# A change to a kernel

A Trainium2 kernel in raw Bass. Each change is traced through the code before it is run; then its result is given, and at the end why.

## The inputs

From the reference program:

~~~python
D_MODEL = 2048
BATCH = 1
SEQ = 256
DEPTH = 2
CHUNK = 64
Q_BLOCK = 128
N_A = DEPTH // 2
N_B = DEPTH - N_A
PLE_DIM = 256
RMS_EPS = 1e-6
NEG_INF = -1e30
SB_HEAD_DIM = 128
SB_HEADS = D_MODEL // SB_HEAD_DIM
SB_WIDTH = SB_HEADS * SB_HEAD_DIM
QK_NOPE_DIM = 128
QK_ROPE_DIM = 64
V_HEAD_DIM = 128
MLA_HEADS = D_MODEL // V_HEAD_DIM
Q_LORA_RANK = D_MODEL // 4
KV_LORA_RANK = D_MODEL // 4
MLA_WIDTH = MLA_HEADS * V_HEAD_DIM
QK_HEAD_DIM = QK_NOPE_DIM + QK_ROPE_DIM
ROPE_THETA = 10000.0
DEPTH_2 = 1
N_META = 16
MIX_WIDTH = D_MODEL
GLA_WIDTH = MIX_WIDTH // 2
POOL_WIDTH = MIX_WIDTH - GLA_WIDTH
GLA_HEADS = 4
GLA_DV = GLA_WIDTH // GLA_HEADS
GLA_DK = GLA_DV // 2
GLA_KW = GLA_HEADS * GLA_DK
GATE_RANK = 16
GATE_TAU = 16.0
POOL_WINDOWS = (2, 4, 8, 16)
POOL_GROUPS = len(POOL_WINDOWS)
POOL_GC = POOL_WIDTH // POOL_GROUPS
D_FF = 4 * D_MODEL
EPS = 1e-6
D_IN = 2 * GLA_KW + 2 * GLA_WIDTH + GATE_RANK + POOL_WIDTH
_drawn_inputs = setup_inputs
def setup_inputs(seed=0):
    out = dict(first_inputs(seed))
    for name, value in second_inputs(seed + 1).items():
        if name != "x":
            out[name + "_2"] = value
    return out
def setup_inputs(seed=0):
    import zlib
    import numpy as np
    out = dict(_drawn_inputs(seed))
    spreads = {}
    factors = {'norm1_w_2': 5.315,
     'gate_b_2': 6.104,
     'gla_norm_w_2': 8.0,
     'norm2_w_2': 14.298,
     'final_norm_w_2': 7.708,
     'pool_scale_2': 3.217}
    for name, (base, spread) in spreads.items():
        noise = np.random.default_rng([zlib.crc32(name.encode()), seed]).standard_normal(out[name].shape)
        drawn = base * np.exp(spread * noise) if base else spread * noise
        out[name] = __import__('jax').numpy.asarray(drawn.astype(out[name].dtype))
    for name, factor in factors.items():
        out[name] = (out[name] * factor).astype(out[name].dtype)
    return out
~~~

## The kernel

This version passes the check below. Parts that the changes do not touch are left out, as marked.

~~~python
from contextlib import ExitStack
import numpy as np
import concourse.bass as bass
from concourse import mybir
F32 = mybir.dt.float32
F32R = mybir.dt.float32r
ALU = mybir.AluOpType
ACT = mybir.ActivationFunctionType
AX = mybir.AxisListType.X
P = 128
SEQ = 256
TT = SEQ // P
D = 2048
KT = D // P
CH = 512
# ... lines 16 to 19 left out
HEADS = 16
# ... lines 21 to 31 left out
GRANK = 16
TAU = 16.0
WINDOWS = (2, 4, 8, 16)
PGC = 256
# ... lines 36 to 42 stand in the diff
KVC = (LORA + ROPE) // 2
LEN = SEQ + META
RING = 4
FIRST = {1: [2, 3], 2: [4], 3: [5], 4: [6], 5: [7]}
# ... lines 47 to 50 left out
def plan():
    deep = KT // 2
    st = [
        Stage("qk", "w_in_a", 8, deep, 2, CH), Stage("v", "w_in_a", 4, deep, 2, CH),
# ... lines 55 to 73 left out
def join(*hooks):
    return {u: [f for h in hooks for f in h.get(u, [])] for u in sorted({u for h in hooks for u in h})}
SLOTS = HEADS // 2
# ... lines 77 to 79 left out
def constants():
# ... lines 81 to 86 left out
    parts = {
        "ident": s == t,
        "suffix": s >= t,
        "ones": np.ones((P, P)),
# ... lines 91 to 102 left out
def build(nc, w, const, out):
    S, units = plan()
    table, where = constants()
    ctx = ExitStack()
    with ctx:
# ... lines 108 to 113 left out
        def sb(name, shape, dt, at):
            return nc.alloc_sbuf_tensor_at(name, shape, dt, offset=at)
        KB = 1024
        raw = sb("raw", [P, RING, UNIT], F32, region(16 * KB))
        whi = sb("whi", [P, RING, UNIT], F32R, region(16 * KB))
        wlo = sb("wlo", [P, RING, UNIT], F32R, region(16 * KB))
        x = sb("x", [P, TT, D], F32, region(16 * KB))
        nat_at = region(16 * KB)
        nat = sb("nat", [P, TT, D], F32, nat_at)
        r0, r1, r2 = region(32 * KB), region(32 * KB), region(16 * KB)
        stg_at = region(8 * KB)
        r3 = region(8 * KB)
        r4 = region(9 * KB + 512)
        ahi = sb("ahi", [P, KT, SEQ], F32R, r0)
        alo = sb("alo", [P, KT, SEQ], F32R, r0 + 16 * KB)
        bhi = sb("bhi", [P, KT, SEQ], F32R, r1)
        blo = sb("blo", [P, KT, SEQ], F32R, r1 + 16 * KB)
# ... lines 131 to 134 left out
        gains = sb("gains", [P, D], F32, r3)
        tab = sb("tab", [P, table.shape[1]], F32, region(table.shape[1] * 4))
        p_at = region(8 * KB)
        phi = sb("phi", [P, 2, 2, SEQ], F32R, p_at)
        plo = sb("plo", [P, 2, 2, SEQ], F32R, p_at + 4 * KB)
# ... lines 140 to 147 left out
        rden = sb("rden", [P, 2, 4], F32, st_at + 640)
        eps = sb("eps", [P, 1], F32, st_at + 704)
        psrc = sb("psrc", [P, 2, TT, 2 * P], F32, r2)
        qkT = sb("qkT", [P, 2 * HEADS, SEQ], F32, r1)
# ... lines 152 to 157 stand in the diff
        kvT = sb("kvT", [P, LK, 2, SEQ], F32R, r2)
        kvhi, kvlo = kvT[:, :, 0, :], kvT[:, :, 1, :]
        cqhi = sb("cqhi", [P, LK, SEQ], F32R, r2 + 8 * KB)
        cqlo = sb("cqlo", [P, LK, SEQ], F32R, r2 + 12 * KB)
        sB = sb("sB", [P, 2, 3 * P], F32, r3)
        pB = sb("pB", [P, 2, 3 * P], F32, r3 + 3 * KB)
        qn = sb("qn", [P, 2, 2, SEQ], F32, r4)
        qr = sb("qr", [P, 2, SEQ], F32, r4 + 4 * KB)
        krT = sb("krT", [P, 2, SEQ], F32, r4 + 6 * KB)
        roped = sb("roped", [P, TT, 2 * ROPE], F32, r4 + 8 * KB)
        turn = sb("turn", [P, TT, 2, ROPE // 2], F32, r4 + 9 * KB)
        kraw = sb("kraw", [P, TT, 2, ROPE], F32, r4)
        vC = sb("vC", [P, TT, GLA_H * DV], F32, r0)
        kend = sb("kend", [P, TT, GKW], F32, r0 + 8 * KB)
        kTc = sb("kTc", [P, GLA_H, SEQ], F32, r0 + 12 * KB)
        q4 = sb("q4", [P, GLA_H, TT, 4, CHUNK], F32, r0 + 16 * KB)
        kT = sb("kT", [P, GLA_H, LEN], F32, r0 + 24 * KB)
        kvM = sb("kvM", [P, DK + DV], F32, r0 + 29 * KB)
        vT = sb("vT", [P, 2 * GLA_H, LEN], F32, nat_at)
        kendT = sb("kendT", [P, GLA_H, SEQ], F32, nat_at + 12 * KB)
        eG = sb("eG", [P, GLA_H, SEQ], F32, stg_at + 4 * KB)
        eM = sb("eM", [P, GLA_H, META], F32, r2 + 5 * KB)
        mT = sb("mT", [P, 3, GLA_H, 2 * META], F32, r2 + 5 * KB + 256)
        gwT = sb("gwT", [P, KT, 2 * GRANK], F32R, r4)
        graw = sb("graw", [P, KT, GRANK], F32, r4 + 3 * KB)
# ... lines 183 to 185 left out
        logg = sb("logg", [P, TT, GKW], F32, r2 + 8 * KB)
        loggM = sb("loggM", [P, GKW], F32, r2 + 12 * KB)
        msc = sb("msc", [P, GKW], F32, r2 + 14 * KB)
        yhi, ylo = ahi[:, 8:, :], alo[:, 8:, :]
        put = [sb(f"put{g}", [P, 2, LEN], F32, p_at + g * 2 * LEN * 4 if g < 3 else r4 + 4608) for g in range(4)]
        run = [sb(f"run{i}", [P, 2, LEN], F32, r4 + i * 2 * LEN * 4) for i in range(2)]
        metax = sb("metax", [P, D], F32, r3)
        state = sb("state", [P, 2, 4, DV], F32, r3)
        glrT = sb("glrT", [P, LEN], F32, r4 + 4608)
        diag = sb("diag", [P, TT, P], F32, r4 + 5696)
        diagM = sb("diagM", [P, META], F32, r4 + 6720)
        rsB = sb("rsB", [P, LEN], F32, r4 + 6784)
        gw2 = sb("gw2", [P, GKW], F32, r2 + 3 * KB)
        decay = sb("decay", [P, GLA_H, 4], F32, r2 + 7 * KB)
        sc = sb("sc", [P, TT, P], F32, r4 + 8 * KB)
        scaledM = sb("scaledM", [P, KT, META], F32, r4 + 8 * KB)
# ... lines 202 to 206 left out
        tp = [ctx.enter_context(nc.psum_tensor(f"tp{p}", [P, CH], F32)) for p in range(2)]
        xb = [ctx.enter_context(nc.psum_tensor(f"xb{p}", [P, CH], F32)) for p in range(2)]
        def const_of(name, rows=P):
            a, n = where[name]
            return tab[0:rows, a:a + n]
        ident = const_of("ident")
# ... lines 213 to 215 left out
        def sem(name):
            if name not in sems:
                sems[name] = ctx.enter_context(nc.semaphore(name))
            return sems[name]
# ... lines 220 to 225 left out
        order = [("gcol", 1), ("x0", 8), ("p", 2), ("qk", 16), ("norms", 1), ("ogA", 8), ("x1", 8), ("x2", 8), ("ckv", 2), ("kr", 1),
# ... lines 227 to 229 left out
        whole = ("gcol", "norms", "qk", "kr", "uq", "rsb", "qdec", "kend", "vT", "kvM")
# ... lines 231 to 257 left out
        def unit_source(s, j, uu):
            if s.name == "pool":
                return w["pool_w_2"][0, 2 * j:2 * j + 2].rearrange("g (k p) n -> p (g k) n", p=P)
            base = {"uv2": 2 * CH, "v": 2 * D, "g": 3 * D, "q2": 0, "k2": GKW, "v2": V0,
                    "r2": V0 + GLA_H * DV, "pu": V0 + 2 * GLA_H * DV + GRANK}.get(s.name, 0)
# ... lines 263 to 280 left out
        def _(sp):
# ... lines 282 to 317 left out
            sp.dma_start(tab[:, P:], const[:, P:]).then_inc(sem("tab_in"), 16)
# ... lines 319 to 325 left out
            sp.wait_ge(sem("attA_o"), HEADS // 2)
# ... lines 327 to 343 left out
            sp.wait_ge(sem("attB_o"), HEADS // 2)
# ... lines 345 to 376 left out
        def _(pe):
            b = [0]
            def product(s, j, hi, lo, r=0, rc=0, hooks={}, need=None, banks=None, behind=1, free=None):
# ... lines 380 to 386 left out
                for uu in range(s.units):
                    for hook in hooks.get(uu, []):
                        hook()
# ... lines 390 to 405 left out
            def batch(parts, r=0):
# ... lines 407 to 410 left out
                for src, k, o in parts:
                    mm = pe.transpose(tp[n % 2][:, o:o + k], src, ident[0:k, 0:k])
# ... lines 413 to 419 left out
            def ready(name, f):
# ... lines 421 to 429 left out
                else:
                    evacuated(S["g"].c0 + j if name == "ogA" else gate_chunk_at(j))
# ... lines 432 to 435 left out
            def turns(name, plan):
                return {uu: [lambda f=f: turn(name, f) for f in fs] for uu, fs in plan.items()}
# ... lines 438 to 461 left out
            s = S["qk"]
            product(s, 0, ahi, alo, need="x0", hooks=join(turns("x0", FIRST), {6 + l: [lambda l=l: turn_p(l)] for l in range(2)}))
# ... lines 464 to 472 left out
            product(s, 7, ahi, alo, hooks=turns_staged("qk", {4: [12, 13]}, 6))
# ... lines 474 to 476 left out
            product(S["v"], 0, ahi, alo, hooks=join(turns_staged("qk", {4: [14, 15]}, 7), {6: [turn_norms]}))
            def logits(c):
                if c == 0:
                    pe.wait_ge(sem("tab_in"), 16)
                    pe.wait_ge(tp_done, b[0])
                else:
                    pe.wait_ge(sem("attA_z"), 2 * c)
                for i in range(2):
                    h, z = 2 * c + i, xb[i]
                    pe.matmul(z[:, 0:SEQ], qkT[:, HEADS + h, 0:P], qkT[:, h, :], start=True, stop=True)
# ... lines 487 to 498 stand in the diff
                if c % 2 == 0:
                    pe.wait_ge(evac_act, S["v"].c0 + c // 2 + 1)
                    pe.wait_ge(evac_dve, S["v"].c0 + c // 2 + 1)
                for i in range(2):
                    h, o, w_ = 2 * c + i, tp[0][:, i * SEQ:(i + 1) * SEQ], zA[:, c % 2, i, :]
                    v = slice(h * HD, (h + 1) * HD)
                    pe.matmul(o[:, 0:P], w_[:, 0:P], vA[:, 0, v], start=True, stop=True)
                    pe.matmul(o[:, P:2 * P], w_[:, P:2 * P], vA[:, 0, v], start=True, stop=False)
                    mm = pe.matmul(o[:, P:2 * P], w_[:, 2 * P:3 * P], vA[:, 1, v], start=False, stop=True)
                mm.then_inc(sem("attA_out"), 1)
            def attention_part(m):
# ... lines 510 to 518 stand in the diff
            for j in range(1, 4):
                product(S["v"], j, ahi, alo, hooks=attention_of(j - 1))
# ... lines 521 to 527 stand in the diff
                batch([(metax[0:META, k * P:(k + 1) * P], META, k * META) for k in range(KT)])
            def post(layer, y, x1, x2):
                ab = "ab"[layer]
                def gates_out():
                    pe.wait_ge(evac_act, gate_chunk_at(3) + 1)
                for j in range(4):
                    product(S[f"out_{ab}"], j, bhi, blo, need=y if j == 0 else None, free=gates_out if layer and j == 0 else None, hooks=turns(y, OG_LATE if layer == 0 else SPREAD) if j == 0 else {})
# ... lines 535 to 538 left out
                for j in range(4):
                    hooks = turns(x2, ALONG[j]) if j else turns(x1, SPREAD)
                    if layer and j == 3:
                        hooks = join(hooks, {6: [turn_meta]})
                    product(S[f"gate{layer}"], j, *((ahi, alo) if layer else (bhi, blo)), need=x1 if j == 0 else None, hooks=hooks)
            post(0, "ogA", "x1", "x2")
            product(S["ckv"], 0, ahi, alo, need="x2", hooks=turns("x2", LAST))
# ... lines 546 to 552 left out
            product(S["cq"], 0, ahi, alo, hooks=join({4: [kv_scaled]}, turns_staged("ckv", {4: [0], 5: [1]}, c + 1, c), {7: [turn_k_rope]}))
# ... lines 554 to 611 left out
            for c in range(SLOTS):
                more = c + 1 < SLOTS
                for k, (query, uu) in enumerate(slot_units(c)):
# ... lines 615 to 637 left out
            def turn_rs():
# ... lines 639 to 642 left out
                ones = const_of("ones")
# ... lines 644 to 855 left out
        def _(act):
            ptr = [0]
            def split_to(target, r=0):
                for u in range(ptr[0], target):
# ... lines 860 to 865 left out
                    if g is None:
                        act.activation(whi[:, u % RING, 0:n], raw[:, u % RING, 0:n], ACT.Copy).then_inc(hi_done, 1)
                    else:
                        for k in range(kt):
                            c = slice(k * cols, (k + 1) * cols)
                            m = act.activation(whi[:, u % RING, c], raw[:, u % RING, c], ACT.Copy, scale=gcol[:, g + k:g + k + 1])
                        m.then_inc(hi_done, 1)
                ptr[0] = max(ptr[0], target)
            def along(s, j, hooks={}, r=0):
                for uu in range(s.units):
                    split_to(min(s.u0 + j * s.units + uu + 4, units), r)
                    for hook in hooks.get(uu, []):
                        hook()
            def his(name, dst, gain, plan):
                return {uu: [lambda f=f: hi_batch(name, f, dst, gain) for f in fs] for uu, fs in plan.items()}
            def hi_mixed(f):
                n = BATCH["mixed", f][0]
                act.wait_ge(tp_full, n + 1)
                src = tp[n % 2][:, :].rearrange("p (i t) -> p i t", i=2)
                for i in range(2):
                    g = GC["gla"] + i if f < 4 else GC["pool"] + 2 * (f - 4) + i
                    m = act.activation(ahi[:, 2 * f + i, :], src[:, i, :], ACT.Copy, scale=gcol[:, g:g + 1])
# ... lines 888 to 892 left out
            def hi_batch(name, f, dst, gain=None, at=None):
                n, k = BATCH[name, f][0], f if at is None else at
                act.wait_ge(tp_full, n + 1)
                src = tp[n % 2][:, :].rearrange("p (i t) -> p i t", i=2)
                if gain is None:
                    m = act.activation(dst[:, 2 * k:2 * k + 2, :], src, ACT.Copy)
                else:
                    for i in range(2):
                        m = act.activation(dst[:, 2 * k + i, :], src[:, i, :], ACT.Copy, scale=gcol[:, gain + 2 * k + i:gain + 2 * k + i + 1])
# ... lines 902 to 915 left out
            def scaled(dst, src, norm, t):
                return act.activation(dst, src, ACT.Copy, scale=rs[:, RS[norm], t:t + 1])
            act.wait_ge(sem("eps_set"), 1)
            act.activation(warm[:, 0:1], eps_col, ACT.Copy)
# ... lines 920 to 924 left out
            s = S["qk"]
            for uu in range(1, s.units):
                if uu < 6:
                    hi_batch("x0", uu + 2, ahi, GC["pre0"])
                else:
                    n = BATCH["p", uu - 6][0]
                    act.wait_ge(tp_full, n + 1)
                    act.activation(phi[:, uu - 6], tp[n % 2][:, :].rearrange("p (i t) -> p i t", i=2), ACT.Copy).then_inc(tp_hi, 1)
# ... lines 933 to 936 left out
            s = S["qk"]
            act.wait_ge(sem("pre0_rs"), 1)
            def qk_chunk(q, i=None):
                r = 0 if i is None else i * (2 * s.units)
                along(s, q, r=r)
# ... lines 942 to 950 left out
            def softplus_abs(c):
                act.wait_ge(sem("attA_z"), 2 * c + 2)
                act.activation(tA[:, :, :], zA[:, c % 2], ACT.Abs).then_inc(sem("attA_t"), 1)
            def softplus_exp(c):
                act.wait_ge(sem("attA_t"), 3 * c + 1)
                act.activation(tA[:, :, :], tA[:, :, :], ACT.Exp, scale=-1.0).then_inc(sem("attA_t"), 1)
# ... lines 957 to 980 stand in the diff
                scaled(vA[:, 0, j * CH:(j + 1) * CH], acc[(s.c0 + j) % 2][0][:, :], "pre0", 0).then_inc(evac_act, 1)
            def silu_out(bank, par, norm):
                for t in range(TT):
                    m = act.activation(stg[:, par, t, :], bank[t][:, :], ACT.Silu, scale=rs[:, RS[norm], t:t + 1])
                m.then_inc(evac_act, 1)
            s = S["g"]
            for j in range(4):
                along(s, j, join(attention_of(3 + j), his("ogA", bhi, None, OG_EARLY) if j == 3 else {}))
# ... lines 989 to 992 left out
            def meta_in():
# ... lines 994 to 1001 left out
                act.activation(lhi[:, :, 0:META], scaledM[:, :, :], ACT.Copy).then_inc(tp_hi, 1)
                act.wait_ge(sem("latents_in"), 32)
                act.activation(gwT[:, :, 0:GRANK], graw[:, :, :], ACT.Copy).then_inc(sem("latents_hi"), 1)
# ... lines 1005 to 1007 left out
            def post(layer, y, x1, x2, gain, norms):
                s = S[f"out_{'ab'[layer]}"]
                for j in range(4):
                    p = (s.c0 + j) % 2
                    along(s, j, his(y, bhi, None, OG_LATE if layer == 0 else SPREAD) if j == 0 else {})
# ... lines 1013 to 1025 left out
                for j in range(4):
                    p = (s.c0 + j) % 2
                    split_to(s.u0 + j + 4)
                    if j:
                        hi_batch(x1, j - 1, ahi if layer else bhi)
                    ended(s, j)
                    for t in range(TT):
                        m = act.activation(pp[:, t, j * CH:(j + 1) * CH], acc[p][t][:, :], ACT.Copy)
                    m.then_inc(evac_act, 1)
                s = S[f"gate{layer}"]
                for j in range(4):
                    c, p = s.c0 + j, (s.c0 + j) % 2
                    def last_squares(j=j):
                        act.wait_ge(x_done, 8 * layer + 4 + j)
                        squares(norms, j - 1, x)
                    hooks = join({4: [last_squares]}, his(x2, x4hi if layer else ahi, gain, ALONG[j])) if j else his(x1, ahi if layer else bhi, None, SPREAD)
                    along(s, j, join(hooks, {6: [meta_in], 7: [meta_root]}) if layer and j == 3 else hooks)
# ... lines 1043 to 1046 left out
            def x_norm(layer, norms, junk=None):
                act.wait_ge(x_done, 8 * layer + 8)
                squares(norms, 3, x, junk)
                sqrt_of(norms)
            post(0, "ogA", "x1", "x2", None, "pre1")
# ... lines 1052 to 1058 left out
            along(s, 0, join(his("x2", ahi, None, LAST), {5: [lambda: x_norm(0, "pre1")]}))
# ... lines 1060 to 1062 left out
            along(s, 1)
# ... lines 1064 to 1071 left out
            along(s, 0, his("ckv", kvhi, GC["kvl"], {4: [0], 5: [1]}))
# ... lines 1073 to 1076 left out
            for j in range(s.chunks):
                ended(s, j)
                for i in range(2):
                    m = act.activation(knT[:, 2 * j + i, :], acc[(s.c0 + j) % 2][i][:, SEQ:], ACT.Copy)
                m.then_inc(evac_act, 1)
                along(s, j)
# ... lines 1083 to 1085 left out
            def values_out(name, j, at):
# ... lines 1087 to 1089 left out
                act.activation(vB[:, 0, at * CH:(at + 1) * CH], acc[(s.c0 + j) % 2][0][:, :], ACT.Copy).then_inc(evac_act, 1)
# ... lines 1091 to 1103 left out
            for c in range(SLOTS):
                for query, uu in slot_units(c):
                    if uu % 4 == 3:
# ... lines 1107 to 1110 left out
                        for i in range(2):
                            act.wait_ge(sem("attB_t"), 2 * c + i + 1)
                            act.activation(pB[:, i, :], acc[0][i][:, 0:3 * P], ACT.Copy).then_inc(sem("attB_pt"), 1)
# ... lines 1114 to 1141 left out
            def gate_abs():
                for t in range(TT + 1):
                    act.wait_ge(sem("graw"), t + 1)
                    act.activation(soft[t], (tp[0], tp[1], xb[1])[t][0:(P if t < TT else META), :], ACT.Abs).then_inc(sem("lg"), 1)
# ... lines 1146 to 1169 left out
            def columns(name, j, dst, hooks={}):
# ... lines 1171 to 1173 left out
                act.activation(dst, acc[(s.c0 + j) % 2][0][:, 0:LEN], ACT.Copy).then_inc(evac_act, 1)
# ... lines 1175 to 1178 left out
            def head_out(h):
                act.wait_ge(sem("gla_out"), h + 1)
                act.activation(nat[:, :, h * DV:(h + 1) * DV], tp[1][:, :].rearrange("p (t d) -> p t d", t=TT), ACT.Copy).then_inc(sem("gla_o"), 1)
# ... lines 1182 to 1193 left out
            for j, hooks in enumerate(({}, {1: [lambda: head_out(0)], 3: [lambda: head_out(1)]},
                                       {1: [lambda: head_out(2)], 3: [lambda: head_out(3)]}, {1: [heads_root]})):
                columns("pu", j, put[j][:, 0, :], hooks)
            def hi_pooled(g):
                act.wait_ge(sem("pooled_y"), g + 1)
                act.activation(yhi[:, 2 * g:2 * g + 2, :], run[YAT[g]][:, :, META:], ACT.Copy).then_inc(sem("pooled_hi"), 1)
            s = S["r2"]
            for j in range(2):
                p = (s.c0 + j) % 2
                along(s, j, join({0: [lambda: hi_pooled(3)]}, his_mixed({6: [0], 7: [1]})) if j else
# ... lines 1204 to 1209 left out
            for j in range(2):
# ... lines 1211 to 1213 left out
                act.activation(nat[:, 0, (2 + j) * CH:(3 + j) * CH], acc[c % 2][0][:, :], ACT.Copy).then_inc(evac_act, 1)
            for f in (2, 3):
                hi_mixed(f)
            def added(s, j):
# ... lines 1218 to 1220 left out
                act.activation(stg[:, p, 0, :], acc[p][0][:, :], ACT.Copy).then_inc(evac_act, 1)
            s = S["out2"]
            for j in range(4):
# ... lines 1224 to 1226 left out
                along(s, j, join({4: [last_squares]}, his("x5", x5hi, GC["norm2"], ALONG[j])) if j else his_mixed(MIXED_LATE))
# ... lines 1228 to 1232 left out
            def up_hi(n, i):
                act.wait_ge(sem("up_h"), 2 * n + i + 1)
                kt = 4 * (n % 4) + 2 * i
                act.activation(ahi[:, kt:kt + 2, :], zT[:, n % 2, 2 * i:2 * i + 2, :], ACT.Copy).then_inc(sem("mlp_hi"), 1)
            def up_his(n):
                return {1: [lambda: up_hi(n, 0), lambda: up_hi(n, 1)]}
            for q in range(DFF // D):
                s = S[f"up{q}"]
                for j in range(4):
                    if j:
                        hooks = up_his(4 * q + j - 1)
                    else:
                        hooks = {} if q else join(his("x5", x5hi, GC["norm2"], LAST), {4: [x5_norm]})
                    along(s, j, hooks)
# ... lines 1247 to 1249 left out
                    for ct, bk in enumerate(up_banks(q, j)):
# ... lines 1251 to 1254 left out
                        act.activation(zT[:, n % 2, ct, :], bk[:, SEQ:2 * SEQ], ACT.Copy).then_inc(sem("up_half"), 1)
                s = S[f"down{q}"]
                for j in range(4):
                    along(s, j, {} if j else up_his(4 * q + 3))
# ... lines 1259 to 1275 left out
        def _(dve):
            ptr = [0]
            def split_to(target, r=0):
                for u in range(ptr[0], target):
# ... lines 1280 to 1283 left out
                    if g is None:
                        dve.tensor_tensor(wlo[:, u % RING, 0:n], raw[:, u % RING, 0:n], whi[:, u % RING, 0:n].bitcast(F32),
                                          ALU.subtract).then_inc(lo_done, 1)
                    else:
                        for k in range(kt):
                            c = slice(k * cols, (k + 1) * cols)
                            m = dve.scalar_tensor_tensor(out=wlo[:, u % RING, c], in0=raw[:, u % RING, c], scalar=gcol[:, g + k:g + k + 1],
# ... lines 1291 to 1298 stand in the diff
            def los(name, hi, lo, gain, plan):
                return {uu: [lambda f=f: lo_batch(name, f, hi, lo, gain) for f in fs] for uu, fs in plan.items()}
            def copies(name, dst, plan):
                return {uu: [lambda f=f: copy_batch(name, f, dst[:, 2 * f:2 * f + 2, :]) for f in fs] for uu, fs in plan.items()}
            def ended(s, j, r=0):
                dve.wait_ge(unit_used, s.u0 + (j + 1) * s.units + r)
            def bank(n):
                return tp[n % 2][:, :].rearrange("p (i t) -> p i t", i=2)
            def lo_batch(name, f, hi, lo, gain=None):
# ... lines 1308 to 1310 left out
                if gain is None:
                    m = dve.tensor_tensor(lo[:, tiles, :], bank(n), hi[:, tiles, :].bitcast(F32), ALU.subtract)
                else:
                    for i in range(2):
                        g = gain(f, i) if callable(gain) else gain + 2 * f + i
                        m = dve.scalar_tensor_tensor(out=lo[:, 2 * f + i, :], in0=bank(n)[:, i, :], scalar=gcol[:, g:g + 1],
                                                     in1=hi[:, 2 * f + i, :].bitcast(F32), op0=ALU.mult, op1=ALU.subtract)
# ... lines 1318 to 1336 left out
            def norms_out(name, a, b_):
                n = BATCH[name, 0][0]
                dve.wait_ge(tp_full, n + 1)
                dve.tensor_copy(gcol[:, a:b_], tp[n % 2][:, a:b_]).then_inc(tp_done, 1)
            norms_out("gcol", 0, 16)
# ... lines 1342 to 1345 left out
            s = S["qk"]
            for uu in range(1, s.units):
                if uu < 6:
                    lo_batch("x0", uu + 2, ahi, alo, GC["pre0"])
                else:
                    n, k = BATCH["p", uu - 6]
                    dve.wait_ge(tp_hi, k + 1)
                    dve.tensor_tensor(plo[:, uu - 6], bank(n), phi[:, uu - 6].bitcast(F32), ALU.subtract).then_inc(tp_done, 1)
# ... lines 1354 to 1356 left out
            s = S["qk"]
            def qk_chunk(q, i=None):
                r = 0 if i is None else i * (2 * s.units)
                rb = 0 if i is None else i * 4
                def turned():
                    for f in (2 * q - 2, 2 * q - 1):
                        at = 2 * f if i is None else 2 * f + i * 8
                        copy_batch("qk", f, qkT[:, bass.ds(at, 2), :], rb)
                along(s, q, {4: [turned]} if q else {}, r)
# ... lines 1366 to 1374 left out
            def scores_out_a(c):
                dve.wait_ge(sem("attA_logits"), c + 1)
                dve.wait_ge(sem("tab_in"), 16)
                if c >= 2:
                    dve.wait_ge(sem("attA_out"), c - 1)
                for i in range(2):
                    dve.scalar_tensor_tensor(out=zA[:, c % 2, i, :], in0=xb[i][:, 0:3 * P], scalar=HD ** -0.5, in1=const_of("strict_neg"),
                                             op0=ALU.mult, op1=ALU.add).then_inc(sem("attA_z"), 1)
            def softplus(c):
# ... lines 1384 to 1389 stand in the diff
                for i in range(2):
                    m = dve.tensor_tensor(zA[:, c % 2, i, :], zA[:, c % 2, i, :], tp[i][:, 0:3 * P], ALU.subtract)
                m.then_inc(sem("attA_d"), 1)
            def outputs_out(c):
                dve.wait_ge(sem("attA_out"), c + 1)
                dve.tensor_copy(nat[:, :, 2 * c * HD:2 * (c + 1) * HD].rearrange("p t (i d) -> p i t d", i=2),
                                tp[0][:, :].rearrange("p (i t d) -> p i t d", i=2, t=TT)).then_inc(sem("attA_o"), 1)
            def attention_of(n):
                def part(m):
# ... lines 1399 to 1414 stand in the diff
                dve.wait_ge(evac_act, c + 1)
                dve.wait_ge(outputs_done, n)
                cols = slice(j * CH, (j + 1) * CH)
# ... lines 1418 to 1424 stand in the diff
                n, k = BATCH["meta", 0]
                dve.wait_ge(tp_full, n + 1)
                dve.tensor_tensor(scaledM[:, :, :], tp[n % 2][:, 0:KT * META].rearrange("p (k m) -> p k m", m=META),
                                  gcol[:, GC["norm1"]:GC["norm1"] + KT][:, :, None].to_broadcast((P, KT, META)), ALU.mult).then_inc(sem("meta_scaled"), 1)
                dve.wait_ge(tp_hi, k + 1)
                dve.tensor_tensor(llo[:, :, 0:META], scaledM[:, :, :], lhi[:, :, 0:META].bitcast(F32), ALU.subtract).then_inc(tp_done, 1)
                dve.wait_ge(sem("latents_hi"), 1)
                dve.tensor_tensor(gwT[:, :, GRANK:], graw[:, :, :], gwT[:, :, 0:GRANK].bitcast(F32), ALU.subtract).then_inc(sem("latents_lo"), 1)
# ... lines 1433 to 1438 left out
            def post(layer, y, x1, x2, gain, norms):
                s = S[f"out_{'ab'[layer]}"]
                for j in range(4):
                    p = (s.c0 + j) % 2
                    along(s, j, los(y, bhi, blo, None, OG_LATE if layer == 0 else SPREAD) if j == 0 else {})
# ... lines 1444 to 1456 left out
                for j in range(4):
                    cols = slice(j * CH, (j + 1) * CH)
                    for t, done in enumerate((evac_dve, x_done)):
                        dve.scalar_tensor_tensor(out=x[:, t, cols], in0=nat[:, t, cols], scalar=rs[:, RS["post"], t:t + 1],
                                                 in1=x[:, t, cols], op0=ALU.mult, op1=ALU.add).then_inc(done, 1)
                    if j >= 1:
                        lo_batch(x1, j - 1, *((ahi, alo) if layer else (bhi, blo)))
                    split_to(s.u0 + j + 4)
                s = S[f"gate{layer}"]
                for j in range(4):
                    c, p = s.c0 + j, (s.c0 + j) % 2
                    hooks = los(x2, x4hi if layer else ahi, x4lo if layer else alo, gain, ALONG[j]) if j else los(x1, ahi if layer else bhi, alo if layer else blo, None, SPREAD)
                    along(s, j, join(hooks, {6: [meta_in], 7: [meta_rs]}) if layer and j == 3 else hooks)
# ... lines 1470 to 1474 left out
            post(0, "ogA", "x1", "x2", None, "pre1")
            s = S["ckv"]
            p = s.c0 % 2
            along(s, 0, join(los("x2", ahi, alo, None, LAST), {5: [lambda: norm_of("pre1")]}))
# ... lines 1479 to 1481 left out
            along(s, 1)
# ... lines 1483 to 1494 left out
            def k_rope_out():
                dve.wait_ge(tp_full, n + 1)
                dve.wait_ge(sem("kr_zero"), 1)
                dve.tensor_copy(krT[0:ROPE, 0, :], tp[n % 2][0:ROPE, 0:SEQ])
                dve.tensor_copy(krT[ROPE:P, 1, :], tp[n % 2][ROPE:P, 0:SEQ]).then_inc(tp_done, 1)
            along(s, 0, join(los("ckv", kvhi, kvlo, GC["kvl"], {4: [0], 5: [1]}), {7: [k_rope_out]}))
# ... lines 1501 to 1504 left out
            for j in range(s.chunks):
# ... lines 1506 to 1511 left out
                along(s, j)
# ... lines 1513 to 1515 left out
            def values_out(name, j, at):
                s = S[name]
                along(s, j)
# ... lines 1519 to 1524 left out
            def roped_out(j):
                n = BATCH["uq", 2 * j + 1][0]
                dve.wait_ge(tp_full, n + 1)
                dve.tensor_copy(qr[:, j % 2, :], tp[n % 2][:, 0:SEQ]).then_inc(tp_done, 1)
# ... lines 1529 to 1587 left out
            def rs_out():
                n = BATCH["rsb", 0][0]
                dve.wait_ge(tp_full, n + 1)
                dve.tensor_copy(rsB[:, :], tp[n % 2][:, 0:LEN]).then_inc(tp_done, 1)
# ... lines 1592 to 1601 left out
            def log_gates():
                for t in range(TT + 1):
# ... lines 1604 to 1607 left out
                    dve.scalar_tensor_tensor(out=dst, in0=src, scalar=0.0, in1=soft, op0=ALU.min, op1=ALU.subtract).then_inc(sem("logg"), 1)
# ... lines 1609 to 1639 left out
            def turned_out(name, f, dst):
                n = BATCH[name, f][0]
                dve.wait_ge(tp_full, n + 1)
                dve.tensor_copy(dst, tp[n % 2][:, 0:dst.shape[-1] * (TT if len(dst.shape) > 2 else 1)].rearrange("p (t d) -> p t d", t=TT)
                                if len(dst.shape) > 2 else tp[n % 2][:, 0:dst.shape[-1]]).then_inc(tp_done, 1)
# ... lines 1645 to 1656 left out
            def head_in(h):
# ... lines 1658 to 1662 left out
                dve.tensor_scalar(sc[:, :, :], tp[0][:, 0:SEQ].rearrange("p (t c) -> p t c", t=TT), 3e38, -3e38, ALU.min, ALU.max).then_inc(sem("gla_clip"), 1)
# ... lines 1664 to 1691 left out
            def pooled(g):
# ... lines 1693 to 1702 left out
                dve.scalar_tensor_tensor(out=at[:, :, META:], in0=at[:, :, META:], scalar=1.0 / WINDOWS[g], in1=u[:, :, META:],
                                         op0=ALU.mult, op1=ALU.subtract).then_inc(sem("pooled_y"), 1)
            def lo_pooled(g):
                dve.wait_ge(sem("pooled_hi"), g + 1)
                dve.tensor_tensor(ylo[:, 2 * g:2 * g + 2, :], run[YAT[g]][:, :, META:], yhi[:, 2 * g:2 * g + 2, :].bitcast(F32),
                                  ALU.subtract).then_inc(sem("pooled_lo"), 1)
# ... lines 1709 to 1712 left out
            along(S["r2"], 0, {0: [lambda: pooled(0)], 2: [lambda: lo_pooled(0), lambda: pooled(1)],
                               4: [lambda: lo_pooled(1), lambda: pooled(2)], 6: [lambda: lo_pooled(2), lambda: pooled(3)]})
            along(S["r2"], 1, join({0: [lambda: lo_pooled(3)], 1: [lambda: heads_gated(0)]},
                                   los("mixed", ahi, alo, mixed_gain, {6: [0], 7: [1]})))
# ... lines 1717 to 1732 left out
            for j in range(4):
                along(S["out2"], j, los("x5", x5hi, x5lo, GC["norm2"], ALONG[j]) if j else los("mixed", ahi, alo, mixed_gain, MIXED_LATE))
                added(S["out2"], j)
            def up_lo(n, i):
                dve.wait_ge(sem("mlp_hi"), 2 * n + i + 1)
                kt = 4 * (n % 4) + 2 * i
                dve.tensor_tensor(alo[:, kt:kt + 2, :], zT[:, n % 2, 2 * i:2 * i + 2, :], ahi[:, kt:kt + 2, :].bitcast(F32),
                                  ALU.subtract).then_inc(sem("mlp_lo"), 1)
# ... lines 1741 to 1747 left out
            for q in range(DFF // D):
                s = S[f"up{q}"]
                for j in range(4):
# ... lines 1751 to 1753 left out
                    else:
                        hooks = {} if q else join(los("x5", x5hi, x5lo, GC["norm2"], LAST), {4: [norm2_squared]})
                    along(s, j, hooks)
                    for ct, bk in enumerate(up_banks(q, j)):
# ... lines 1758 to 1764 left out
                for j in range(4 if q < DFF // D - 1 else 3):
                    along(s, j, {} if j else up_los(4 * q + 3))
# ... lines 1767 to 1778 left out
            along(s, 3)
# ... lines 1780 to 1801 left out
        def _(pool):
            step = [0]
            cos = const_of("cos").rearrange("p (t i c) -> p t i c", t=TT, i=2)
            sin = const_of("sin").rearrange("p (t i c) -> p t i c", t=TT, i=2)
# ... lines 1806 to 1810 left out
                pool.wait_ge(sem("rope_step"), step[0])
            def rotate(a, b_):
                op(dst[:, :, :, 0:half], a, cos, ALU.mult)
                op(turn[:, :, :, :], b_, sin, ALU.mult)
                op(dst[:, :, :, 0:half], dst[:, :, :, 0:half], turn[:, :, :, :], ALU.subtract)
# ... lines 1816 to 1821 stand in the diff
            pool.wait_ge(evac_act, s.c0 + 2)
            pool.wait_ge(evac_dve, s.c0 + 2)
            rotate(kraw[:, :, :, 0:half], kraw[:, :, :, half:ROPE]).then_inc(sem("k_roped"), 1)
            for j in range(SLOTS):
                pool.wait_ge(evac_act, q_chunk_at(j) + 1)
# ... lines 1827 to 1837 left out
            for h in range(GLA_H):
                pool.wait_ge(sem("gla_clip"), h + 1)
                pool.tensor_tensor(sc[:, :, :], sc[:, :, :], const_of("gla_causal")[:, None, :].to_broadcast((P, TT, P)), ALU.mult).then_inc(sem("gla_sc"), 1)
# ... lines 1841 to 1862 left out
~~~

## The check

Each version is built for the chip and then run in the instruction-level simulator with its race detector on. The run must end, and the outputs must be finite and agree with the reference within bounds. A version can fail by a data race, a semaphore race, a deadlock, NaN or inf, wrong values, a read of memory that it has not written, or a refusal by the build. The simulator fills memory that was never written with NaN and refuses most reads of bytes that still belong to an earlier tile.

## Change 1, to the kernel above

~~~diff
--- before.py
+++ after.py
@@ -36,7 +36,7 @@
 DFF = 4 * D
 LAST = {3: [6], 4: [7]}
 SPREAD = {1: [3], 2: [4], 3: [5], 4: [6], 5: [7]}
-OG_EARLY, OG_LATE = {5: [0], 6: [1], 7: [2]}, {0: [3], 1: [4], 2: [5], 3: [6], 4: [7]}
+OG_EARLY, OG_LATE = {6: [0], 7: [1, 2]}, {0: [3], 1: [4], 2: [5], 3: [6], 4: [7]}
 MIXED_LATE = {1: [4], 2: [5], 3: [6], 4: [7]}
 ALONG = {1: {4: [0], 5: [1]}, 2: {4: [2], 5: [3]}, 3: {4: [4], 5: [5]}}
 UNIT = 1024
@@ -152,6 +152,9 @@
         vA = sb("vA", [P, TT, D], F32, r2)
         zA = sb("zA", [P, 2, 2, 3 * P], F32, r3)
         tA = sb("tA", [P, 2, 3 * P], F32, r4)
+        tAhi = sb("tAhi", [P, 2, 3 * P], F32R, r4 + 3 * KB)
+        tAlo = sb("tAlo", [P, 2, 3 * P], F32R, r4 + 6 * KB)
+        sums_of = sb("sums_of", [P, 2, P], F32R, r3 + 6 * KB)
         pp = sb("pp", [P, TT, D], F32, r2)
         knT = sb("knT", [P, HEADS, SEQ], F32, r1)
         vB = sb("vB", [P, TT, D], F32, r1 + 16 * KB)
@@ -487,12 +490,15 @@
                     mm = pe.matmul(z[:, SEQ:SEQ + P], qkT[:, HEADS + h, P:SEQ], qkT[:, h, P:SEQ], start=True, stop=True)
                 mm.then_inc(sem("attA_logits"), 1)
             def later_sums(c):
-                pe.wait_ge(sem("attA_m"), c + 1)
+                pe.wait_ge(sem("attA_lo"), c + 1)
+                pe.wait_ge(sem("suffix_rounded"), 2)
                 if c:
                     pe.wait_ge(sem("attA_o"), c)
                 for i in range(2):
-                    pe.matmul(tp[i][:, 0:3 * P], const_of("suffix"), tA[:, i, :], start=True, stop=False)
-                    mm = pe.matmul(tp[i][:, P:2 * P], const_of("ones"), tA[:, i, 2 * P:3 * P], start=False, stop=True)
+                    pe.matmul(tp[i][:, 0:3 * P], sums_of[:, 0, :], tAhi[:, i, :], start=True, stop=False)
+                    pe.matmul(tp[i][:, 0:3 * P], sums_of[:, 0, :], tAlo[:, i, :], start=False, stop=False)
+                    pe.matmul(tp[i][:, P:2 * P], sums_of[:, 1, :], tAhi[:, i, 2 * P:3 * P], start=False, stop=False)
+                    mm = pe.matmul(tp[i][:, P:2 * P], sums_of[:, 1, :], tAlo[:, i, 2 * P:3 * P], start=False, stop=True)
                 mm.then_inc(sem("attA_sums"), 1)
             def values(c):
                 pe.wait_ge(sem("attA_w"), c + 1)
@@ -510,9 +516,9 @@
                 c, r = m // 6, m % 6
                 if r == 0 and c < HEADS // 2:
                     logits(c)
-                if r == 0 and 1 <= c <= HEADS // 2:
+                if r == 1 and 1 <= c <= HEADS // 2:
                     later_sums(c - 1)
-                if r == 3 and 1 <= c <= HEADS // 2:
+                if r == 4 and 1 <= c <= HEADS // 2:
                     values(c - 1)
             def attention_of(n):
                 return {uu: [lambda m=8 * n + uu: attention_part(m)] for uu in range(8)}
@@ -521,7 +527,7 @@
             for j in range(4):
                 hooks = attention_of(3 + j)
                 if j == 3:
-                    hooks = join(hooks, {5: [lambda: pe.wait_ge(sem("attA_o"), HEADS // 2)]}, turns("ogA", OG_EARLY))
+                    hooks = join(hooks, {6: [lambda: pe.wait_ge(sem("attA_o"), HEADS // 2)]}, turns("ogA", OG_EARLY))
                 product(S["g"], j, ahi, alo, hooks=hooks)
             def turn_meta():
                 pe.wait_ge(sem("meta_in"), 16)
@@ -957,24 +963,34 @@
             def softplus_log(c):
                 act.wait_ge(sem("attA_t"), 3 * c + 2)
                 act.activation(tA[:, :, :], tA[:, :, :], ACT.Ln, bias=1.0).then_inc(sem("attA_t"), 1)
+            def softplus_hi(c):
+                act.wait_ge(sem("attA_m"), c + 1)
+                if c:
+                    act.wait_ge(sem("attA_sums"), c)
+                act.activation(tAhi[:, :, :], tA[:, :, :], ACT.Copy).then_inc(sem("attA_hi"), 1)
             def weights(c):
                 act.wait_ge(sem("attA_d"), c + 1)
                 act.activation(zA[:, c % 2], zA[:, c % 2], ACT.Exp).then_inc(sem("attA_w"), 1)
             def attention_of(n):
                 def part(m):
                     c, r = m // 6, m % 6
-                    if r == 1 and 1 <= c <= HEADS // 2:
-                        weights(c - 1)
                     if r == 1 and c < HEADS // 2:
                         if c:
-                            act.wait_ge(sem("attA_sums"), c)
+                            act.wait_ge(sem("attA_lo"), c)
                         softplus_abs(c)
+                    if r == 2 and 1 <= c <= HEADS // 2:
+                        weights(c - 1)
                     if r == 2 and c < HEADS // 2:
                         softplus_exp(c)
                     if r == 3 and c < HEADS // 2:
                         softplus_log(c)
+                    if r == 4 and c < HEADS // 2:
+                        softplus_hi(c)
                 return {uu: [lambda m=8 * n + uu: part(m)] for uu in range(8)}
             s = S["v"]
+            act.wait_ge(sem("tab_in"), 16)
+            for i, name in enumerate(("suffix", "ones")):
+                act.activation(sums_of[:, i, :], const_of(name), ACT.Copy).then_inc(sem("suffix_rounded"), 1)
             for j in range(4):
                 along(s, j, attention_of(j - 1) if j else {})
                 ended(s, j)
@@ -1291,8 +1307,10 @@
                                                          in1=whi[:, u % RING, c].bitcast(F32), op0=ALU.mult, op1=ALU.subtract)
                         m.then_inc(lo_done, 1)
                 ptr[0] = max(ptr[0], target)
-            def along(s, j, hooks={}, r=0):
+            def along(s, j, hooks={}, r=0, ahead={}):
                 for uu in range(s.units):
+                    for hook in ahead.get(uu, []):
+                        hook()
                     split_to(min(s.u0 + j * s.units + uu + 4, units), r)
                     for hook in hooks.get(uu, []):
                         hook()
@@ -1384,6 +1402,9 @@
                 dve.wait_ge(sem("attA_t"), 3 * (c + 1))
                 dve.scalar_tensor_tensor(out=tA[:, :, :], in0=zA[:, c % 2], scalar=0.0, in1=tA[:, :, :], op0=ALU.max,
                                          op1=ALU.add).then_inc(sem("attA_m"), 1)
+            def softplus_lo(c):
+                dve.wait_ge(sem("attA_hi"), c + 1)
+                dve.tensor_tensor(tAlo[:, :, :], tA[:, :, :], tAhi[:, :, :].bitcast(F32), ALU.subtract).then_inc(sem("attA_lo"), 1)
             def less_sums(c):
                 dve.wait_ge(sem("attA_sums"), c + 1)
                 dve.wait_ge(sem("attA_z"), 2 * c + 2)
@@ -1399,16 +1420,18 @@
                     c, r = m // 6, m % 6
                     if r == 0 and c < HEADS // 2:
                         scores_out_a(c)
-                    if r == 0 and 1 <= c <= HEADS // 2:
+                    if r == 1 and 1 <= c <= HEADS // 2:
                         less_sums(c - 1)
-                    if r == 3 and 1 <= c <= HEADS // 2:
+                    if r == 4 and c < HEADS // 2:
+                        softplus_lo(c)
+                    if r == 4 and 1 <= c <= HEADS // 2:
                         outputs_out(c - 1)
-                    if r == 4 and c < HEADS // 2:
-                        softplus(c)
                 return {uu: [lambda m=8 * n + uu: part(m)] for uu in range(8)}
+            def softplus_of(n):
+                return {uu: [lambda c=(8 * n + uu) // 6: softplus(c)] for uu in range(8) if (8 * n + uu) % 6 == 4 and (8 * n + uu) // 6 < HEADS // 2}
             s = S["v"]
             for j in range(4):
-                along(s, j, attention_of(j - 1) if j else join(copies("qk", qkT, {4: [14, 15]}), {6: [lambda: norms_out("norms", 16, 98)]}))
+                along(s, j, ahead=softplus_of(j - 1) if j else {}, hooks=attention_of(j - 1) if j else join(copies("qk", qkT, {4: [14, 15]}), {6: [lambda: norms_out("norms", 16, 98)]}))
                 ended(s, j)
                 scaled(vA[:, 1, j * CH:(j + 1) * CH], acc[(s.c0 + j) % 2][1][:, :], "pre0", 1).then_inc(evac_dve, 1)
             def gated(c, p, j, outputs_done, n):
@@ -1418,7 +1441,7 @@
                 dve.tensor_tensor(nat[:, :, cols], nat[:, :, cols], stg[:, p, :, :], ALU.mult).then_inc(evac_dve, 1)
             s = S["g"]
             for j in range(4):
-                along(s, j, join(attention_of(3 + j), los("ogA", bhi, blo, None, OG_EARLY) if j == 3 else {}))
+                along(s, j, ahead=softplus_of(3 + j), hooks=join(attention_of(3 + j), los("ogA", bhi, blo, None, OG_EARLY) if j == 3 else {}))
                 gated(s.c0 + j, (s.c0 + j) % 2, j, sem("attA_o"), 2 * (j + 1))
             rsM = rs[0:META, 7, 0:1]
             def meta_in():
@@ -1816,6 +1839,7 @@
                 op(dst[:, :, :, half:ROPE], a, sin, ALU.mult)
                 op(turn[:, :, :, :], b_, cos, ALU.mult)
                 return pool.tensor_tensor(dst[:, :, :, half:ROPE], dst[:, :, :, half:ROPE], turn[:, :, :, :], ALU.add)
+            pool.wait_ge(sem("attA_o"), HEADS // 2)
             pool.memset(krT[:, :, :], 0.0).then_inc(sem("kr_zero"), 1)
             pool.wait_ge(sem("tab_in"), 16)
             s = S["ckv"]
~~~

### Trace

1. Hunks in order.
 - `OG_EARLY` becomes `{6: [0], 7: [1, 2]}` (tp batches "ogA").
 - New `tAhi`, `tAlo` (r4+3 KB, r4+6 KB) and `sums_of` (r3+6 KB), all F32R.
 - `later_sums` waits `attA_lo` and `suffix_rounded`, and issues four F32R matmuls per head into tp[0], tp[1].
 - PE slots: `later_sums` moves r0→r1, `values` r3→r4; the `attA_o` wait moves to unit 6.
 - ACT: new `softplus_hi` at r4, `weights` r1→r2, `softplus_abs` waits `attA_lo`, two copies fill `sums_of`.
 - DVE: `along` gains `ahead`; `softplus` goes there; new `softplus_lo` at r4; `less_sums` r0→r1, `outputs_out` r3→r4.
 - Pool: waits `attA_o` 8 before the krT memset.

2. Bytes. `tA` is 2·384·4 = 3072 B, so tA, tAhi and tAlo fill r4+0..9216; r4 has 9728. `zA` is 2·2·384·4 = 6144 B, so `sums_of` (2·128·4 = 1024 B) takes r3+6144..7168 of 8192. Nothing in this phase's printed tiles intersects except krT, below.

3. Later owners. krT lies at r4+6..8 KB, inside tAlo. The memset could have struck tAlo at any time, but `pool.wait_ge(sem("attA_o"), HEADS // 2)` precedes it. Count 8 comes from `outputs_out(7)`, after `attA_out` 8, from PE values(7), issued after later_sums(7). Matmuls start and complete in program order, so tAlo's last reader is finished. `roped` (r4+8 KB) is written by Pool behind the same wait. `kr_zero` is awaited only in `k_rope_out`, long after. Does anything before `attA_o` 8 need Pool? No printed Pool instruction precedes the memset; the few hidden lines sit among helpers. `gains` covers `sums_of`; its load is in hidden lines, though SP shows an `attA_o` wait of 8. Tiles declared in hidden lines cannot be checked.

4. `sums_of` source. Both copies read `tab[:, P:]` columns after `tab_in` 16; "ident" takes the first P columns. Values 0 and 1 survive rounding. Each copy increments `suffix_rounded`, both from ACT, and PE waits for 2. Can this new ACT wait block? At the end of qk ACT has split through v.u0+2, so PE can still run those units. SP's `tab_in` transfer was already needed by `logits(0)` one chunk later. Its position among the weight loads is left out; nothing printed closes a cycle.

5. Slot table, head pair c, m counted from v chunk 1.
 - DVE: scores 6c, ahead softplus 6c+4, lo 6c+4, less_sums 6c+7, outputs 6c+10.
 - ACT: abs 6c+1, exp 6c+2, log 6c+3, hi 6c+4, weights 6c+8.
 - PE: logits 6c, later_sums 6c+7, values 6c+10.

 For c=0: 0,4,4,7,10 / 1,2,3,4,8 / 0,7,10. For c=3: 18,22,22,25,28 / 19,20,21,22,26 / 18,25,28. For c=7: 42,46,46,49,52 / 43,44,45,46,50 / 42,49,52. All 56 slots exist (0..55).

6. Does PE ever wait for something at its own slot or later? The split at slot m prepares unit m+3, whose ring slot needs unit m-1 used. `behind=1` may delay that use past hook m; the body is left out, so the strict case is taken: PE hook m may need only slots below m. later_sums(c) at 6c+7 needs `attA_lo` c+1 and `attA_o` c, both DVE 6c+4. values(c) at 6c+10 needs `attA_w` from ACT 6c+8. logits(c) at 6c needs scores at 6c-6. All are strictly earlier, with v evacuations for c=0,2,4,6 needed at m=10,22,34,46 and ready after chunks ending before m=0, and at 7, 15, 23.

7. ACT against DVE at slot 6c+4. ACT hi waits `attA_m` c+1. Were softplus a normal hook, DVE would first split unit 6c+7, which needs ACT's split of it, done before ACT's hook. With `ahead`, softplus waits only `attA_t` 3c+3, from ACT slot 6c+3, whose split needs unit 6c+2 used; DVE split that long ago. Then lo waits `attA_hi` c+1. hi also waits `attA_sums` c, PE slot 6c+1. weights(c-1) at 6c+2 waits `attA_d` c, DVE 6c+1, which waits `attA_sums` c, PE 6c+1. No cycle. At chunk edges (c=2, m=16; c=6, m=40) DVE first finishes evacuation, which waits for PE's units through m=15, or `gated`, which waits for ACT's `evac_act` after m=39 and for `attA_o`, raised by DVE itself. That holds.

8. Hazards on tA. `softplus_abs(c)` overwrites tA: last reader is lo(c-1), covered by `attA_lo` c; hi(c-1) finished before lo(c-1) ran. Does lo(c) read DVE's own fresh softplus output unsafely? `attA_hi` c+1 was raised after ACT waited `attA_m` c+1, so the write has completed.

9. Hazards on tAhi and tAlo. hi(c) overwrites tAhi after `attA_sums` c (PE readers) and after abs(c)'s `attA_lo` c (DVE reader). lo(c) overwrites tAlo at 6c+4; DVE passed `attA_sums` c inside less_sums(c-1) at 6c+1. For c=0 neither has a reader. PE's wait on `attA_lo` implies tAhi too.

10. zA and banks. scores_out(c) waits `attA_out` c-1, so zA[c%2] is free of values(c-2). It reads xb after `attA_logits`; logits(c) overwrites xb after `attA_z` 2c. later_sums(c) writes tp[0] and tp[1] after `attA_o` c, which follows less_sums(c-1) and outputs_out(c-1). values(c) writes tp[0] after `attA_w`, hence after less_sums(c) read it. later_sums(0) is behind logits(0)'s `tp_done` wait, norms batch included.

11. Accumulation. Only the first of the four matmuls has start=True over 0:3P; the others add in covered columns. The sum is suffix·(hi+lo) plus ones·(hi+lo) on P:2P: the same quantity, with the hi/lo remainder retained. Both operands are F32R in SBUF, 384 columns stay within one bank, and producers write F32R through Copy and subtract. Masked entries give softplus 0, so no inf arises.

12. ogA. At m=54 PE waits `attA_o` 8, raised by DVE at 52, so tp is free. Turn 0 at 54; turns 1 and 2 at 55. Turn 2 reuses turn 0's bank, drained by DVE at 54. Its data, columns 512..767, was gated after g chunk 1. ACT and DVE handle [1, 2] in the same order. Late turn 3 at out_a unit 0 needs batch 1 drained at slot 55. Unit 2 consumes f=2, already done.

13. gated(j) needs `attA_o` 2,4,6,8 after m=31,39,47,55; outputs by then give 4,5,7,8. DVE itself issued those, so no self-block.

14. Weighing: no fault follows from the printed lines. The riskiest new access is tAlo under krT, closed by Pool's `attA_o` wait of 8; next is hi(c) over tAhi, closed by `act.wait_ge(sem("attA_sums"), c)`. What remains is an unseen tile in r3 or r4 and the place of the `tab_in` load. The forecast is a pass.

Verdict before the run: it passes the check (chance of passing: 87 in 100).

### Result

The version passed the check. It also gave the right result on a Trainium2 chip.

## Why change 1 passed

A near version failed with a data race:

~~~text
RaceCondition: Single-core race (core 0)
WRITE(tAlo_80) without proper synchronization with prior op WRITE(krT_92) which is Pool instruction #5, but this WRITE is only synchronized with Pool instructions through #4.
Prior Instruction I-18979 :  PL Memset out=[dt.float32@krT_92_set:[[512, 128], [1, 512]]] mode=Const constant=0  update:S[kr_zero]++1
Current Instruction I-16454 : DVE TensorTensor wait:S[attA_hi]>=1 out=[dt.float32r@tAlo_80_set:[[768, 128], [1, 768]]] in=[dt.float32@tA_78_set:[[768, 128], [1, 768]], dt.float32@tAhi_79_set:[[768, 128], [1, 768]]] op=AluOpType.subtract  update:S[attA_lo]++1
~~~

From that version to this one:

~~~diff
--- before.py
+++ after.py
@@ -1840,4 +1840,5 @@
                 op(turn[:, :, :, :], b_, cos, ALU.mult)
                 return pool.tensor_tensor(dst[:, :, :, half:ROPE], dst[:, :, :, half:ROPE], turn[:, :, :, :], ALU.add)
+            pool.wait_ge(sem("attA_o"), HEADS // 2)
             pool.memset(krT[:, :, :], 0.0).then_inc(sem("kr_zero"), 1)
             pool.wait_ge(sem("tab_in"), 16)
~~~

The likeliest break was shared bytes. `tAlo` starts at `r4 + 6 * KB` and is 2·384·4 = 3072 B. `krT` starts at the same offset and is 2·256·4 = 2048 B, so all of `krT` lies inside `tAlo`. In the kernel before the change, `tA` took only the first 3072 B of r4 during attention, so an unguarded memset touched none of its bytes.

Here Pool first executes `pool.wait_ge(sem("attA_o"), HEADS // 2)`. Count 8 comes from `outputs_out(7)`, which waits for `attA_out` 8. `values(7)` raises that on PE after `later_sums(7)`, and matmuls complete in program order. The last write and last read of `tAlo` are therefore over.

The near version lacks exactly this wait. Its message pairs I-18979, the Pool memset of `krT`, with I-16454, the `tAlo` subtraction waiting `attA_hi` >= 1, which is `softplus_lo(0)`. DVE was synchronized with Pool only through #4, and the memset is #5.

Not run on the chip: an early memset would leave `tAlo` remainders in the halves of `krT` that `k_rope_out` does not rewrite; a late one would zero remainders in use.

The deciding rule, from the message and the code: two engines writing the same bytes need a semaphore chain, whatever the tile names.

The trace in hindsight. The forecast was right. Step 3 decided it: it found the overlap, named the Pool wait that closes it, and followed count 8 back to the last reader. Recounted: slots 6c+4, 6c+7, 6c+8 and 6c+10, m from 0 to 55, and 4, 5, 7, 8 outputs at the `gated` calls all hold. Steps 3, 4 and 6 rested partly on left-out lines: the `gains` load and hidden tiles, the place of the `tab_in` load, and the body behind `behind=1`. The pass settles for the simulator that these cause no race or deadlock, and the chip gave the right result as well.

To carry over. When a change places a new tile at a fixed offset, list every tile that shares those bytes, including one another engine merely clears for a later phase, and find the semaphore chain that orders that clear after the new tile's last use.
